# A change to a kernel

A Trainium2 kernel in raw Bass. Each change is traced through the code before it is run; then its result is given, and at the end why.

## The inputs

From the reference program:

~~~python
D_MODEL = 1024
BATCH = 1
SEQ = 256
DEPTH = 2
N_MEM = 256
D_FF = 2816
EPS = 1e-6
GLA_HEADS = 4
GLA_DK = D_MODEL // 2 // GLA_HEADS
GLA_DV = D_MODEL // GLA_HEADS
GLA_GATE_RANK = 16
GLA_GATE_TAU = 16.0
GLA_CHUNK = 64
MLA_HEADS = 8
MLA_Q_RANK = 384
MLA_KV_RANK = 256
MLA_NOPE = 128
MLA_ROPE = 64
MLA_DV = 128
ROPE_BASE = 10000.0
Q_BLOCK = 128
MEM_HEADS = 4
MEM_DH = 128
MEM_Q_WIDTH = MEM_HEADS * MEM_DH
MIX_WIDTH = D_MODEL + MEM_Q_WIDTH
GLA_WIDTHS = (GLA_HEADS * GLA_DK, GLA_HEADS * GLA_DK, GLA_HEADS * GLA_DV,
              GLA_GATE_RANK, GLA_HEADS * GLA_DV, MEM_Q_WIDTH)
GLA_IN = sum(GLA_WIDTHS)
GLA_SPLITS = tuple(int(c) for c in np.cumsum(GLA_WIDTHS)[:-1])
MLA_WIDTHS = (MLA_Q_RANK, MLA_KV_RANK, MLA_ROPE, MEM_Q_WIDTH)
MLA_IN = sum(MLA_WIDTHS)
MLA_SPLITS = tuple(int(c) for c in np.cumsum(MLA_WIDTHS)[:-1])
N_GLA = (DEPTH + 1) // 2
N_MLA = DEPTH // 2
HEAD_DIM = 64
N_TOK_HEADS = 12
N_KV_HEADS = 3
GQA_GROUP = N_TOK_HEADS // N_KV_HEADS
def setup_inputs(seed=0):
    out = dict(first_inputs(seed))
    for name, value in second_inputs(seed + 1).items():
        if name != "x":
            out[name + "_2"] = value
    return out
def setup_inputs(seed=0):
    import zlib
    import numpy as np
    out = dict(_drawn_inputs(seed))
    spreads = {}
    factors = {'ffn1_norm': 2.892,
     'ffn2_norm': 3.92,
     'mem_norm': 8.0,
     'memq_norm': 8.0,
     'memk_norm': 8.0,
     'gla_out_norm': 4.428,
     'mla_q_norm': 8.0,
     'mla_kv_norm': 7.179,
     'mla_qn_norm': 8.0,
     'mla_qr_norm': 8.0,
     'mla_kn_norm': 8.0,
     'mla_kr_norm': 8.0,
     'mem_norm_g_2': 6.487,
     'g_mix_post_2': 20.883,
     'attn_sink_2': 64.0,
     'qk_norm_g_2': 38.906,
     'g_ffn_pre_2': 10.334,
     'g_ffn_post_2': 22.27}
    for name, (base, spread) in spreads.items():
        noise = np.random.default_rng([zlib.crc32(name.encode()), seed]).standard_normal(out[name].shape)
        drawn = base * np.exp(spread * noise) if base else spread * noise
        out[name] = __import__('jax').numpy.asarray(drawn.astype(out[name].dtype))
    for name, factor in factors.items():
        out[name] = (out[name] * factor).astype(out[name].dtype)
    return out
~~~

## The kernel

This version passes the check below. Parts that the changes do not touch are left out, as marked.

~~~python
from contextlib import ExitStack
import numpy as np
import concourse.bass as bass
from concourse import mybir
ALU = mybir.AluOpType
ACT = mybir.ActivationFunctionType
F32 = mybir.dt.float32
F32R = mybir.dt.float32r
U32 = mybir.dt.uint32
AX_X = mybir.AxisListType.X
P = 128
S = 256
TT = S // P
# ... lines 14 to 19 left out
NB = 4
RAW, RING, LEAD = 3, 6, 3
GH, GDK, GDV, GC, GTAU, GRANK = 4, 128, 256, 64, 16.0, 16
MH, NOPE, ROPE, MDV, QR, KVR = 8, 128, 64, 128, 384, 256
XH, XD = 4, 128
CW = QR + KVR + ROPE
QH, KH, HD = 12, 3, 64
QW, KW, MW = QH * HD, KH * HD, 4 * HD
INW = QW + 2 * KW + MW
MASKED = -1e30
def rotation(pos, dims, theta):
    inv = (1.0 / theta ** (np.arange(0, dims, 2, dtype=np.float32) / np.float32(dims))).astype(np.float32)
    ang = pos.astype(np.float32)[:, None] * inv[None, :]
# ... lines 33 to 35 left out
def constants():
    pos = np.arange(S)
    q, k = pos[:, None], pos[None, :]
    cm, sm = rotation(pos, ROPE, 10000.0)
    ca, sa = rotation(pos, HD // 4, 500000.0)
    cr, sr = rotation(pos // 64, HD // 2, 10000.0)
    cc, sc = rotation(pos % 64, HD // 2, 10000.0)
    j, i = np.arange(P)[:, None] % GC, np.arange(GC)[None, :]
    parts = {
        "ident": np.eye(P),
        "causal": by_token(np.where(k <= q, 0.0, MASKED)),
        "band": by_token(np.where(np.abs(q - k) <= 128, 0.0, MASKED)),
        "carry": np.broadcast_to((pos % GC != 0)[None, :], (P, S)),
# ... lines 49 to 53 left out
    at, n = {}, 0
    for name, a in parts.items():
        at[name] = (n, n + a.shape[1])
        n += a.shape[1]
    return at, np.concatenate([np.asarray(a, np.float32) for a in parts.values()], 1)
# ... lines 59 to 62 left out
GAIN_AT = {}
# ... lines 64 to 68 left out
ROW_AT = {"qr": 0, "kr": 64, "qk": 128, "sink": 256}
ROW_W = 256 + QH
def statistics():
    s = []
    for i in range(2):
        s += [(f"mem{i}", "act", 2, D), (f"memk{i}", "dve", TT * XH, XD), (f"ffn1{i}", "act", 2, D),
              (f"mix{i}", "act", 2, D)]
        if i == 0:
            s += [("gla", "act", TT * GH, GDV), ("memq0", "dve", TT * XH, XD)]
        else:
            s += [("cq", "act", 2, QR), ("ckv", "act", 2, KVR), ("kr", "act", 2, ROPE),
                  ("qn", "dve", TT * MH, NOPE), ("qr", "dve", TT * MH, ROPE),
                  ("kn", "dve", TT * MH, NOPE), ("memq1", "dve", TT * XH, XD)]
        s += [(f"ffn2{i}", "act", 2, D)]
    s += [("mem2", "act", 2, D)]
    for b in range(2):
        s += [(f"pre{b}", "act", 2, D)]
        if b == 1:
            s += [("bqk", "dve", TT * (QH + KH), HD)]
        s += [(f"post{b}", "act", 2, D), (f"fpre{b}", "act", 2, D), (f"fpost{b}", "act", 2, D)]
    at, col, index = {}, 0, {"act": 0, "dve": 0}
    for n, (name, who, cols, mean) in enumerate(s):
        index[who] += 1
        at[name] = (n + 1, index[who], who, col, cols, mean)
        col += cols
    return at, col
STAT, STAT_W = statistics()
def model(s):
    for i in range(2):
# ... lines 98 to 105 left out
        s.out(12, "add")
# ... lines 107 to 116 left out
    def rows(self, m, per=1):
# ... lines 118 to 183 left out
def build(nc, units, x_in, mem_in, mem2_in, const_in, gain_in, row_in, alpha_in, post_in, out):
    NU = units.shape[0]
    with ExitStack() as ctx:
        def sb(name, shape, dt=F32):
            return ctx.enter_context(nc.sbuf_tensor(name, shape, dt))
        def sem(name):
            return ctx.enter_context(nc.semaphore(name))
        ps = ctx.enter_context(nc.psum_tensor("ps", [P, 8, 512], F32))
        ps_y = ps[:, 0:4, :].rearrange("p (t j) c -> p t (j c)", t=TT)
# ... lines 193 to 196 left out
        rows = sb("rows", [P, TT, D])
        junk = sb("junk", [P, D])
        act_hi = sb("act_hi", [P, 12, S], F32R)
        act_lo = sb("act_lo", [P, 12, S], F32R)
        sil = sb("sil", [P, 2, S])
        hid = sb("hid", [P, 2, S])
        hid_hi = sb("hid_hi", [P, 2, S], F32R)
        hid_lo = sb("hid_lo", [P, 2, S], F32R)
        arena = sb("arena", [P, 11264])
        prob = sb("prob", [P, NB, TT, S])
        probT = sb("probT", [P, 2, TT, S])
        kmT = sb("kmT", [P, 4, S])
        vm = sb("vm", [P, TT, 512])
        qm = sb("qm", [P, TT, 512])
        qmT = sb("qmT", [P, 4, S])
# ... lines 212 to 214 left out
        row = sb("row", [P, ROW_W])
        alpha = sb("alpha", [GRANK, 512])
        lowT = sb("lowT", [GRANK, S])
# ... lines 218 to 222 left out
        top = sb("top", [P, NB, TT])
        total = sb("total", [P, NB, TT])
        inv = sb("inv", [P, NB, TT])
        es = sb("es", [P, NB, TT])
        def c_(name):
            a, b = CONST_AT[name]
            return const[:, a:b]
        ident = c_("ident")
        def a_(at, n):
            return arena[:, at:at + n]
# ... lines 233 to 259 left out
        score_done = sem("score_done")
        top_ready = sem("top_ready")
        exp_done = sem("exp_done")
        prob_ready = sem("prob_ready")
        probT_done = sem("probT_done")
        probT_ready = sem("probT_ready")
        head_done = sem("head_done")
        head_hi = sem("head_hi")
        head_lo = sem("head_lo")
# ... lines 269 to 281 left out
        def arena3(at, t, n):
            return a_(at, t * n).rearrange("p (t n) -> p t n", t=t)
# ... lines 284 to 287 left out
        m_c = arena3(M_C, TT, CW)
        m_q = arena3(M_Q, TT, MH * (NOPE + ROPE))
        m_kv = arena3(M_Q, TT, MH * (NOPE + MDV))
        m_qnT, m_qrT, m_knT, m_krT = (arena3(M_QN, MH, S), arena3(M_QR, MH // 2, S), arena3(M_KN, MH, S),
                                      a_(M_KR, S))
        b_p, b_qT, b_kT = arena3(B_P, TT, INW), arena3(B_QT, QH // 2, S), arena3(B_KT, KH, S)
        b_kd = a_(B_KD, TT * KH * 2 * HD).rearrange("p (t k e d) -> p t k e d", t=TT, k=KH, e=2)
# ... lines 295 to 309 stand in the diff
                r, g = slice(64 * (h % 2), 64 * (h % 2) + 64), h // (QH // KH)
# ... lines 311 to 323 stand in the diff
            return [[src[:, t, k * width:(k + 1) * width] for t in range(TT)] for k in range(n)]
        @block.sync
        def _(sp):
            def load(u, slot, value=None):
                sp.dma_start(raw[:, slot, :], units[u]).then_inc(raw_landed[slot], 16)
            for u in range(RING):
                if u >= RAW:
# ... lines 331 to 343 left out
        def _(pool):
            nc.gpsimd.memset(minus_half[:], -0.5).then_inc(half_ready, 1)
            pool.wait_ge(half_ready, 1)
            class Stages:
                mems = posts = xs = 0
                done = set()
                def stats(self, *names):
                    for name in names:
                        n, index, who, col, cols, mean = STAT[name]
                        pool.wait_ge(ss_act if who == "act" else ss_dve, index)
                        nc.gpsimd.tensor_scalar(means[:, col:col + cols], sums[:, col:col + cols], 1.0 / mean, EPS,
                                                ALU.mult, ALU.add).then_inc(mean_ready, 1)
# ... lines 356 to 396 left out
        def _(act):
# ... lines 398 to 400 left out
            act.dma_start(row[:], row_in.partition_broadcast(P)).then_inc(params_landed, 16)
            act.dma_start(alpha[:], alpha_in).then_inc(params_landed, 16)
            class Stages:
                u = used = 0
                g = th = 0
                pd = xs = gu = hd = rs = jobs = mems = steps = 0
                junked = 0
                def step(self, ins):
                    ins.then_inc(act_step, 1)
                    self.steps += 1
                    act.wait_ge(act_step, self.steps)
# ... lines 412 to 424 left out
                def take_hi(self, gains, dst):
                    for pair in pairs(list(enumerate(gains))):
                        self.g += 1
                        act.wait_ge(turned, self.g)
                        for n, (k, col) in enumerate(pair):
                            src = ps[:, 6 + (self.g - 1) % 2, n * S:(n + 1) * S]
                            scale = 1.0 if col is None else gain[:, col:col + 1]
                            ins = nc.scalar.activation(act_hi[:, dst + k, :], src, ACT.Copy, scale=scale)
                        ins.then_inc(turn_hi, 1)
                def squares(self, name, src):
                    for t, s_ in enumerate(src):
                        n, col = STAT[name][1], STAT[name][3]
                        self.square(s_, sums[:, col + t:col + t + 1], t == len(src) - 1)
                def square(self, src, total_, last):
                    if self.junked:
                        act.wait_ge(junked, self.junked)
                    ins = nc.scalar.activation(junk[:, 0:src.shape[-1]], src, ACT.Square, accum_out=total_)
# ... lines 442 to 446 left out
                def norm(self, name, g, k, src=None):
                    if src is None:
                        src = x
# ... lines 450 to 453 left out
                    self.squares(name, [src[:, t, :] for t in range(TT)])
                    at = GAIN_AT[g] + k
                    self.take_hi(range(at, at + KD), 0)
# ... lines 457 to 478 left out
                def ffn(self, name, g, k, end):
                    self.norm(name, g, k)
                    def chunk(c, i, i2, base, used):
                        act.wait_ge(unit_used, i * RING + used)
                        nc.scalar.activation(sil[:, c % 2, :], ps[:, 4 + c % 2, 0:S], ACT.Silu).then_inc(sil_ready, 1)
                        act.wait_ge(hid_ready, base + 1 + i2)
# ... lines 485 to 519 left out
                def gla(self):
                    self.split(9)
                    self.projected(9)
                    nc.scalar.activation(a_(G_Q, 1024), ps[:, 0:2, :].rearrange("p a b -> p (a b)"), ACT.Copy,
                                         scale=GDK ** -0.5).then_inc(evac_act, 1)
                    act.wait_ge(gla_dve, 2)
                    self.step(nc.scalar.activation(a_(G_B, 1024), a_(G_A, 1024), ACT.Abs))
                    self.step(nc.scalar.activation(a_(G_B, 1024), a_(G_B, 1024), ACT.Exp, scale=-1.0))
# ... lines 528 to 531 left out
                    nc.scalar.activation(decay[:], last, ACT.Exp, scale=1 / GTAU)
                    for dst, src, sc in ((G_QI, G_A, 1), (G_KJ, G_A, -1), (G_QX, G_B, 1), (G_KD, G_C, 1)):
                        nc.scalar.activation(a_(dst, 1024), a_(src, 1024), ACT.Exp,
                                             scale=sc / GTAU).then_inc(gla_act, 1)
# ... lines 536 to 548 left out
                    at = GAIN_AT["gla_out_norm"]
                    self.take_hi([at + k % 2 for k in range(KD)], 0)
                def pd_dve(self):
                    return EVAC_DVE_GLA
                def mla(self):
# ... lines 554 to 558 left out
                    self.squares("kr", [m_c[:, t, QR + KVR:] for t in range(TT)])
                    self.project(4, [(0, 512, qm)], 512)
                    self.take_hi([GAIN_AT["mla_q_norm"] + k for k in range(3)]
                                 + [GAIN_AT["mla_kv_norm"] + k for k in range(2)], 0)
                    self.project(3, [(0, 1024, m_q[:, :, 0:1024])], 1024)
                    self.project(2, [(0, 512, m_q[:, :, 1024:1536])], 512)
                    self.g += 4 + 2 + 1
# ... lines 566 to 585 stand in the diff
                                       else prob[:, j % NB, t, :])
# ... lines 587 to 606 stand in the diff
        @block.vector
        def _(dve):
            V = nc.vector
            class Stages:
                u = used = g = th = ea = xs = gu = jobs = rr = steps = posts = 0
                def step(self, ins):
                    ins.then_inc(dve_step, 1)
                    self.steps += 1
                    dve.wait_ge(dve_step, self.steps)
# ... lines 616 to 627 left out
                def take_lo(self, gains, dst):
                    for pair in pairs(list(enumerate(gains))):
# ... lines 630 to 632 left out
                        for n, (k, col) in enumerate(pair):
                            src = ps[:, 6 + (self.g - 1) % 2, n * S:(n + 1) * S]
                            ins = V.scalar_tensor_tensor(out=act_lo[:, dst + k, :], in0=src,
                                                         scalar=gain[:, col:col + 1],
                                                         in1=act_hi[:, dst + k, :].bitcast(F32),
                                                         op0=ALU.mult, op1=ALU.subtract)
                        ins.then_inc(turn_taken, 1)
                def take(self, dsts):
                    for pair in pairs(dsts):
                        self.g += 1
                        dve.wait_ge(turned, self.g)
                        for n, (d, col) in enumerate(pair):
                            src = ps[:, 6 + (self.g - 1) % 2, n * S:(n + 1) * S]
                            if col is None:
                                ins = V.tensor_copy(d, src)
                            else:
                                ins = V.tensor_scalar(d, src, gain[:, col:col + 1], None, ALU.mult)
                        ins.then_inc(turn_taken, 1)
                def scaled(self, name, src):
                    n, _, _, col, _, _ = STAT[name]
                    dve.wait_ge(rstd_ready, n)
                    for t in range(TT):
                        V.tensor_scalar(rows[:, t, 0:src.shape[-1]], src[:, t, :], rstd[:, col + t:col + t + 1], None,
                                        ALU.mult).then_inc(rows_ready, 1)
                def norm(self, name, g, k, src=None):
                    self.scaled(name, x if src is None else src)
                    at = GAIN_AT[g] + k
                    self.take_lo(range(at, at + KD), 0)
# ... lines 661 to 667 left out
                def square_sums(self, name, src, heads, width, tmp):
                    n, _, _, col, cols, _ = STAT[name]
                    for t in range(TT):
                        d = tmp[:, t, 0:heads * width].rearrange("p (h w) -> p h w", h=heads)
                        self.step(V.tensor_tensor(d, src[:, t], src[:, t], ALU.mult))
                        ins = V.tensor_reduce(sums[:, col + t * heads:col + (t + 1) * heads], d, AX_X, ALU.add)
                    ins.then_inc(ss_dve, 1)
                def scale_heads(self, name, src, dst, heads, width):
                    n, _, _, col, cols, _ = STAT[name]
                    dve.wait_ge(rstd_ready, n)
                    for t in range(TT):
                        r = rstd[:, col + t * heads:col + (t + 1) * heads].unsqueeze(2).to_broadcast([P, heads, width])
                        ins = V.tensor_tensor(dst[:, t], src[:, t], r, ALU.mult)
                    return ins
                def memory(self, i):
# ... lines 683 to 688 left out
                    k4 = km.rearrange("p t (h d) -> p t h d", h=XH)
                    self.square_sums(f"memk{i}", k4, XH, XD, rows)
                    self.scale_heads(f"memk{i}", k4, k4, XH, XD).then_inc(rows_ready, 1)
                    self.take([(kmT[:, h, :], GAIN_AT["memk_norm"] + i) for h in range(XH)])
# ... lines 693 to 697 left out
                def ffn(self, name, g, k, end):
                    self.norm(name, g, k)
                    def hidden(c, i2, base):
                        dve.wait_ge(sil_ready, base + 1 + i2)
                        V.tensor_tensor(hid[:, c % 2, :], sil[:, c % 2, :], ps[:, 4 + c % 2, S:2 * S],
                                        ALU.mult).then_inc(hid_ready, 1)
                    def low(c, i2, base):
                        dve.wait_ge(hid_hi_ready, base + 1 + i2)
# ... lines 706 to 737 left out
                def end(self, end):
# ... lines 739 to 741 left out
                    if end.startswith(("post", "fpost")):
# ... lines 743 to 746 left out
                        for t in range(TT):
                            ins = V.scalar_tensor_tensor(out=rows[:, t, :], in0=ps_y[:, t, :],
                                                         scalar=rstd[:, col + t:col + t + 1], in1=gpost[:],
                                                         op0=ALU.mult, op1=ALU.mult)
                        ins.then_inc(evac_dve, 1)
                        self.ea_dve_wait()
                        ins = V.tensor_tensor(x[:], x[:], rows[:], ALU.add)
                    else:
                        ins = V.scalar_tensor_tensor(out=x[:], in0=ps_y, scalar=0.5 if end == "half" else 1.0,
                                                     in1=x[:], op0=ALU.mult, op1=ALU.add)
# ... lines 757 to 762 left out
                def ea_dve_wait(self):
                    self.step(V.nop() if False else V.memset(inv[:, 0, 0:1], 0.0))
# ... lines 765 to 768 left out
                def gla(self):
                    self.split(9)
                    self.projected(9)
                    V.tensor_copy(lowT[:], ps[0:GRANK, 4, 0:S]).then_inc(gla_dve, 1)
                    V.tensor_copy(a_(G_K, 1024), ps[:, 2:4, :].rearrange("p a b -> p (a b)")).then_inc(evac_dve, 1)
                    self.ea += 1
                    dve.wait_ge(gla_pe, 1)
                    at = GAIN_AT["gla_b_alpha"]
                    for h in range(GH):
                        ins = V.tensor_scalar(a_(G_A + h * S, S), ps[:, 4 + h // 2, (h % 2) * S:(h % 2 + 1) * S],
                                              gain[:, at + h:at + h + 1], None, ALU.add)
# ... lines 780 to 782 left out
                    self.step(V.scalar_tensor_tensor(out=a_(G_A, 1024), in0=a_(G_A, 1024), scalar=0.0,
                                                     in1=a_(G_B, 1024), op0=ALU.min, op1=ALU.subtract))
                    for h in range(GH):
                        ins = V.tensor_tensor_scan(a_(G_B + h * S, S), c_("carry"), a_(G_A + h * S, S), 0.0,
                                                   ALU.mult, ALU.add)
                    self.step(ins)
# ... lines 789 to 796 left out
                    for n, (dst, src) in enumerate(((G_QI, G_Q), (G_KJ, G_K), (G_QX, G_Q), (G_KD, G_K))):
                        dve.wait_ge(gla_act, 2 + n)
                        V.tensor_tensor(a_(dst, 1024), a_(dst, 1024), a_(src, 1024), ALU.mult).then_inc(gla_dve, 1)
# ... lines 800 to 803 left out
                    self.step(V.memset(a_(G_S, 512), 0.0))
                    dve.wait_ge(gla_pe, 2)
                    mask = c_("tril").bitcast(U32).unsqueeze(1).to_broadcast([P, 8, GC])
                    V.copy_predicated(a_(G_S, 512).rearrange("p (m i) -> p m i", i=GC), mask,
                                      ps[:, 5, :].rearrange("p (m i) -> p m i", i=GC)).then_inc(gla_dve, 1)
                    for t in range(TT):
                        self.g += 1
                        dve.wait_ge(turned, self.g)
                        V.tensor_copy(g_kdT[:, t].rearrange("p h d -> p (h d)"),
                                      ps[:, 6 + (self.g - 1) % 2, :]).then_inc(turn_taken, 1)
                    u4 = ps[:, 4:6, :].rearrange("p a (b v) -> p (a b) v", v=GDV)
                    for n in range(3):
                        dve.wait_ge(gla_pe, 3 + n)
                        for h in range(GH):
                            if n == 0:
                                ins = V.tensor_copy(g_state[:, h, 0, :], u4[:, h, :])
                            else:
                                ins = V.scalar_tensor_tensor(out=g_state[:, h, n, :], in0=g_state[:, h, n - 1, :],
                                                             scalar=decay[:, 4 * h + n:4 * h + n + 1],
                                                             in1=u4[:, h, :], op0=ALU.mult, op1=ALU.add)
# ... lines 824 to 830 left out
                    for t in range(TT):
                        for h in range(GH):
                            w = slice(h * GDV, (h + 1) * GDV)
                            ins = V.scalar_tensor_tensor(out=rows[:, t, w], in0=ps_y[:, t, w],
                                                         scalar=rstd[:, col + t * GH + h:col + t * GH + h + 1],
                                                         in1=g_r[:, t, w], op0=ALU.mult, op1=ALU.mult)
                        ins.then_inc(rows_ready, 1)
                    at = GAIN_AT["gla_out_norm"]
                    self.take_lo([at + k % 2 for k in range(KD)], 0)
                def memory_heads(self, i):
                    q4 = qm[:].rearrange("p t (h d) -> p t h d", h=XH)
# ... lines 842 to 848 stand in the diff
                    c_2, d_ = (rows[:, 1, k * 512:k * 512 + n].rearrange("p (h c) -> p h c", h=heads) for k in range(2))
                    cb, sb_ = (y.unsqueeze(1).to_broadcast([P, heads, half]) for y in (cos, sin))
                    V.tensor_tensor(a, v[:, :, 0, :], cb, ALU.mult)
                    V.tensor_tensor(b, v[:, :, 1, :], sb_, ALU.mult)
                    V.tensor_tensor(c_2, v[:, :, 0, :], sb_, ALU.mult)
                    self.step(V.tensor_tensor(d_, v[:, :, 1, :], cb, ALU.mult))
                    V.tensor_tensor(v[:, :, 0, :], a, b, ALU.subtract)
                    self.step(V.tensor_tensor(v[:, :, 1, :], c_2, d_, ALU.add))
                def mla(self):
                    self.project(8, [(0, CW, m_c)], CW)
                    self.project(4, [(0, 512, qm)], 512)
                    for name, a, b in (("cq", 0, QR), ("ckv", QR, QR + KVR)):
                        n, _, _, col, _, _ = STAT[name]
                        dve.wait_ge(rstd_ready, n)
                        for t in range(TT):
                            ins = V.tensor_scalar(rows[:, t, a:b], m_c[:, t, a:b], rstd[:, col + t:col + t + 1],
                                                  None, ALU.mult)
# ... lines 866 to 872 left out
                    qn, qr = q4[:, :, :, 0:NOPE], q4[:, :, :, NOPE:]
                    self.square_sums("qn", qn, MH, NOPE, rows)
                    self.square_sums("qr", qr, MH, ROPE, rows)
                    self.scale_heads("qn", qn, qn, MH, NOPE).then_inc(rows_ready, 1)
                    self.step(self.scale_heads("qr", qr, qr, MH, ROPE))
                    kr = m_c[:, :, QR + KVR:]
                    n, _, _, col, _, _ = STAT["kr"]
                    for t in range(TT):
                        g = row[:, ROW_AT["qr"]:ROW_AT["qr"] + ROPE].unsqueeze(1).to_broadcast([P, MH, ROPE])
                        V.tensor_tensor(qr[:, t], qr[:, t], g, ALU.mult)
                        self.step(V.scalar_tensor_tensor(out=kr[:, t], in0=kr[:, t],
                                                         scalar=rstd[:, col + t:col + t + 1],
                                                         in1=row[:, ROW_AT["kr"]:ROW_AT["kr"] + ROPE],
                                                         op0=ALU.mult, op1=ALU.mult))
                        cos, sin = (c_(k)[:, t * 32:(t + 1) * 32] for k in ("cos_m", "sin_m"))
# ... lines 888 to 892 left out
                        ins = V.tensor_copy(m_c[:, t, 512:640].rearrange("p (e w) -> p e w", e=2),
                                            kr[:, t].unsqueeze(1).to_broadcast([P, 2, ROPE]))
                    self.step(ins)
                    V.tensor_copy(m_c[:, 1, 0:512], rows[:, 1, 0:512]).then_inc(rows_ready, 1)
                    self.take([(m_qnT[:, h, :], GAIN_AT["mla_qn_norm"]) for h in range(MH)])
                    self.take([(m_qrT[:, h, :], None) for h in range(MH // 2)])
                    self.take([(m_krT, None)])
                    self.project(2, [(0, 1024, m_kv[:, :, 0:1024])], 1024)
                    self.project(2, [(0, 1024, m_kv[:, :, 1024:2048])], 1024)
                    dve.wait_ge(evac_act, self.ea)
                    kn = m_kv.rearrange("p t (h w) -> p t h w", h=MH)[:, :, :, 0:NOPE]
# ... lines 904 to 910 stand in the diff
                    dve.wait_ge(evac_act, self.ea)
                    H = QH + KH
                    qk = b_p[:, :, 0:H * HD].rearrange("p t (h w) -> p t h w", h=H)
                    if b == 1:
                        self.square_sums("bqk", qk, H, HD, rows)
                        self.step(self.scale_heads("bqk", qk, qk, H, HD))
                        for t in range(TT):
                            for h0, h1, at in ((0, QH, 0), (QH, H, HD)):
                                g = row[:, ROW_AT["qk"] + at:ROW_AT["qk"] + at + HD].unsqueeze(1)
                                ins = V.tensor_tensor(qk[:, t, h0:h1], qk[:, t, h0:h1],
                                                      g.to_broadcast([P, h1 - h0, HD]), ALU.mult)
                        self.step(ins)
                    for t in range(TT):
                        if b == 0:
                            w = HD // 8
                            self.rotate(qk[:, t, :, 0:2 * w].rearrange("p h (e c) -> p h e c", e=2), H, w,
                                        *(c_(k)[:, t * w:(t + 1) * w] for k in ("cos_a", "sin_a")))
                        else:
                            for s in range(2):
                                self.rotate(qk[:, t, :, 32 * s:32 * s + 32].rearrange("p h (e c) -> p h e c", e=2),
                                            H, 16, *(c_(k)[:, t * 32 + 16 * s:t * 32 + 16 * s + 16]
                                                     for k in ("cos_b", "sin_b")))
                    for t in range(TT):
                        ins = V.tensor_copy(b_kd[:, t], qk[:, t, QH:H].unsqueeze(2).to_broadcast([P, KH, 2, HD]))
                    ins.then_inc(rows_ready, 1)
# ... lines 936 to 947 stand in the diff
                                                          ALU.add))
                            self.step(V.reciprocal(inv[:, j % NB, :], total[:, j % NB, :]))
                            for t in range(TT):
# ... lines 951 to 978 stand in the diff
            model(Stages())
        @block.tensor
        def _(pe):
            T = nc.tensor
            class Stages:
                u = g = pd = ea = ed = xs = gu = jobs = rr = 0
# ... lines 985 to 996 left out
                def turn(self, tiles):
                    for pair in pairs(tiles):
# ... lines 999 to 1001 left out
                        for n, tile in enumerate(pair):
                            for t in range(TT):
                                at = n * S + t * P
                                ins = T.transpose(ps[:, 6 + (self.g - 1) % 2, at:at + P], tile[t], ident)
# ... lines 1006 to 1011 left out
                def norm(self, name, g, k, src=None):
                    self.ready_rows(2)
                    self.turn(turn_tiles(rows, KD))
                def project(self, n_kt, width, per=1, kt0=0):
# ... lines 1016 to 1018 left out
                    for k in range(n_kt):
# ... lines 1020 to 1023 left out
                        for t in range(TT):
                            tok = slice(t * P, (t + 1) * P)
                            hi, lo = act_hi[:, kt0 + k, tok], act_lo[:, kt0 + k, tok]
                            for a_part, w_part, s0, s1 in ((hi, whi, True, False), (hi, wlo, False, False),
                                                           (lo, whi, False, True)):
                                for j, (a, b) in enumerate(pieces):
                                    ins = T.matmul(ps[:, 2 * t + j, 0:b - a], a_part,
# ... lines 1031 to 1034 left out
                def memory(self, i):
# ... lines 1036 to 1041 left out
                    self.turn(turn_tiles(km, XH))
# ... lines 1043 to 1052 left out
                def ffn(self, name, g, k_, end):
# ... lines 1054 to 1056 left out
                    def columns(slot, out_, last_inc=None):
                        for k in range(KD):
                            w = slice(k * P, (k + 1) * P)
                            T.matmul(out_, whi[:, slot, w], act_hi[:, k, :], start=k == 0, stop=False)
                            T.matmul(out_, whi[:, slot, w], act_lo[:, k, :], start=False, stop=False)
                            ins = T.matmul(out_, wlo[:, slot, w], act_hi[:, k, :], start=False, stop=k == KD - 1)
                        return ins
                    def gate_up(c, slots, i, waits):
                        for n, slot in enumerate(slots):
                            pe.wait_ge(lo_ready, waits[n] + i * RING)
                            columns(slot, ps[:, 4 + c % 2, n * S:(n + 1) * S]).then_inc(unit_used, 1)
                    def down(c, slot, i, wait, base, first=False, last=False):
                        pe.wait_ge(hid_lo_ready, base + i * 2)
                        pe.wait_ge(lo_ready, wait + i * RING)
                        for t in range(TT):
                            tok = slice(t * P, (t + 1) * P)
                            for h_part, w_part, s0, s1 in ((hid_hi, whi, True, False), (hid_hi, wlo, False, False),
                                                           (hid_lo, whi, False, True)):
                                for j in range(2):
                                    ins = T.matmul(ps[:, 2 * t + j, :], h_part[:, c % 2, tok],
# ... lines 1077 to 1097 left out
                def out(self, n, end):
                    pe.wait_ge(head_lo, self.jobs)
                    self.project(n, 1024)
                    self.xs += 1
                    if end != "add":
                        self.ed += 1
                def gla(self):
                    self.banks_free()
                    self.all_taken()
                    for m in range(2 * GH + 1):
                        slot = self.unit()
                        out_ = ps[:, m // 2, (m % 2) * S:(m % 2 + 1) * S]
                        for k in range(KD):
                            w = slice(k * P, (k + 1) * P)
                            T.matmul(out_, whi[:, slot, w], act_hi[:, k, :], start=k == 0, stop=False)
                            T.matmul(out_, whi[:, slot, w], act_lo[:, k, :], start=False, stop=False)
                            ins = T.matmul(out_, wlo[:, slot, w], act_hi[:, k, :], start=False, stop=k == KD - 1)
# ... lines 1115 to 1117 left out
                    for h in range(GH):
                        ins = T.matmul(ps[:, 4 + h // 2, (h % 2) * S:(h % 2 + 1) * S], alpha[:, h * P:(h + 1) * P],
# ... lines 1120 to 1123 left out
                    qi, kj, qx, kd = (arena3(g, GH, S) for g in (G_QI, G_KJ, G_QX, G_KD))
                    pe.wait_ge(gla_dve, 5)
                    for h in range(GH):
                        for t in range(TT):
                            for e in range(2):
                                i0 = t * P + e * GC
                                at = (h * TT + t) * GC
                                ins = T.matmul(ps[e * GC:(e + 1) * GC, 5, at:at + GC], kj[:, h, i0:i0 + GC],
# ... lines 1132 to 1134 left out
                    for t in range(TT):
                        self.g += 1
                        pe.wait_ge(turn_taken, self.g - 2)
                        for h in range(GH):
                            ins = T.transpose(ps[:, 6 + (self.g - 1) % 2, h * P:(h + 1) * P],
# ... lines 1140 to 1143 left out
                    for n in range(3):
# ... lines 1145 to 1147 left out
                        for h in range(GH):
                            ins = T.matmul(ps[:, 4 + h // 2, (h % 2) * GDV:(h % 2 + 1) * GDV], g_kdT[rows_, t, h, :],
# ... lines 1150 to 1157 left out
                    for t in range(TT):
                        for h in range(GH):
                            for e in range(2):
# ... lines 1161 to 1163 left out
                                ins = T.matmul(o, g_sT[r, h, t, :], g_v[r, t, h * GDV:(h + 1) * GDV],
                                               start=True, stop=n == 0)
                                if n > 0:
                                    ins = T.matmul(o, qx[:, h, n * GC:(n + 1) * GC], g_state[:, h, n - 1, :],
                                                   start=False, stop=True)
                    ins.then_inc(gla_pe, 1)
                    self.ready_rows(2)
                    self.turn(turn_tiles(rows, KD))
# ... lines 1172 to 1178 stand in the diff
                    self.project(KD, 512, 2)
                    self.evacs(1, 1)
                    self.ready_rows(1)
                    self.turn(turn_tiles(rows, 5))
                    self.project(3, 1024)
                    self.evacs(1, 1)
                    self.project(3, 512, 2)
                    self.evacs(1, 1)
                    self.ready_rows(1)
                    self.turn([[m_q[:, t, h * 192:h * 192 + NOPE] for t in range(TT)] for h in range(MH)])
                    self.ready_rows(1)
                    self.turn(turn_tiles(m_c, 4))
                    self.turn([[m_c[:, t, 512:640] for t in range(TT)]])
                    self.project(2, 1024, kt0=3)
                    self.evacs(1, 1)
                    self.project(2, 1024, kt0=3)
# ... lines 1195 to 1201 stand in the diff
                    self.project(KD, INW - 1024, 2)
                    self.evacs(1, 1)
                    self.ready_rows(1)
                    self.turn(turn_tiles(b_p, QH // 2))
# ... lines 1206 to 1217 stand in the diff
                                pe.wait_ge(exp_done, base + j - NB + 1)
                            for t in range(TT):
                                for m, (q, k) in enumerate(job["parts"]):
# ... lines 1221 to 1228 stand in the diff
                            for k in range(TT):
                                for t in range(TT):
# ... lines 1231 to 1244 stand in the diff
            model(Stages())
XS = 10
EVAC_DVE_GLA = 5
EVAC_DVE_C = 7
EVAC_ACT_GLA = 2
def kernel(**inputs):
    import concourse.bacc as _bacc
# ... lines 1252 to 1257 left out
    for name, cols in GAINS:
        gains.append(w[name].reshape(cols, P).T)
    const = constants()[1]
    rows = np.concatenate([w["mla_qr_norm"].ravel(), w["mla_kr_norm"].ravel(), w["qk_norm_g_2"].ravel(),
                           w["attn_sink_2"].ravel()])[None]
# ... lines 1263 to 1276 left out
    return np.ascontiguousarray(got.transpose(1, 0, 2)).reshape(1, S, D)
~~~

## The check

Each version is built for the chip and then run in the instruction-level simulator with its race detector on. The run must end, and the outputs must be finite and agree with the reference within bounds. A version can fail by a data race, a semaphore race, a deadlock, NaN or inf, wrong values, a read of memory that it has not written, or a refusal by the build. The simulator fills memory that was never written with NaN and refuses most reads of bytes that still belong to an earlier tile.

## Change 1, to the kernel above

~~~diff
--- before.py
+++ after.py
@@ -295,15 +295,16 @@
         mem_rows, km = arena3(A_MEM, TT, D), arena3(A_KM, TT, 512)
         def memory_jobs(i):
             return [dict(parts=[(qmT[:, h, :], kmT[:, h, :])], v=[vm[:, t, h * XD:(h + 1) * XD] for t in range(TT)],
-                         rows=(0, XD), kt=8 + h, mask=None, sink=None) for h in range(XH)], XD ** -0.5
+                         rows=(0, XD), kt=8 + h, mask=None, sink=None, scale=XD ** -0.5) for h in range(XH)]
         def mla_jobs():
             jobs = []
             for h in range(MH):
                 r = slice(64 * (h % 2), 64 * (h % 2) + 64)
                 v = [m_kv[:, t, h * 256 + NOPE:(h + 1) * 256] for t in range(TT)]
                 jobs.append(dict(parts=[(m_qnT[:, h, :], m_knT[:, h, :]), (m_qrT[r, h // 2, :], m_krT[r, :])],
-                                 v=v, rows=(0, MDV), kt=h, mask=c_("causal"), sink=None))
-            return jobs, (NOPE + ROPE) ** -0.5
+                                 v=v, rows=(0, MDV), kt=h, mask=c_("causal"), sink=None,
+                                 scale=(NOPE + ROPE) ** -0.5))
+            return jobs
         def gqa_jobs(b):
             jobs = []
             for h in range(QH):
@@ -311,13 +312,16 @@
                 v = [b_p[:, t, QW + KW + g * HD:QW + KW + (g + 1) * HD] for t in range(TT)]
                 jobs.append(dict(parts=[(b_qT[r, h // 2, :], b_kT[r, g, :])], v=v, rows=(r.start, HD), kt=h // 2,
                                  mask=c_("band") if b == 0 else None,
-                                 sink=row[:, ROW_AT["sink"] + h:ROW_AT["sink"] + h + 1] if b == 0 else None))
+                                 sink=row[:, ROW_AT["sink"] + h:ROW_AT["sink"] + h + 1] if b == 0 else None,
+                                 scale=HD ** -0.5))
             for h in range(4):
                 r = slice(64 * (h % 2), 64 * (h % 2) + 64)
                 v = [vm[:, t, b * 256 + h * HD:b * 256 + (h + 1) * HD] for t in range(TT)]
                 jobs.append(dict(parts=[(qmT[r, h // 2, :], kmT[r, 2 * b + h // 2, :])], v=v, rows=(r.start, HD),
-                                 kt=QH // 2 + h // 2, mask=None, sink=None))
-            return jobs, HD ** -0.5
+                                 kt=QH // 2 + h // 2, mask=None, sink=None, scale=HD ** -0.5))
+            return jobs
+        def head_out(j, a, m):
+            return ps[a:a + m, 6 + j % 2, 0:S]
         def pairs(tiles):
             return [tiles[n:n + 2] for n in range(0, len(tiles), 2)]
         def turn_tiles(src, n, width=P):
@@ -566,20 +570,20 @@
                     self.project(2, [(0, 1024, m_kv[:, :, 0:1024])], 1024)
                     self.project(2, [(0, 1024, m_kv[:, :, 1024:2048])], 1024)
                     self.g += 4
-                    self.attention(*mla_jobs())
+                    self.attention(mla_jobs())
                 def memory_heads(self, i):
                     self.g += 2
-                    self.attention(*memory_jobs(i))
+                    self.attention(memory_jobs(i))
                 def gqa(self, b):
                     self.project(8, [(0, 1024, b_p[:, :, 0:1024])], 1024)
                     self.project(4, [(0, INW - 1024, b_p[:, :, 1024:INW])], INW - 1024)
                     self.g += 3 + 2 + 1
-                    self.attention(*gqa_jobs(b))
-                def attention(self, jobs, scale):
+                    self.attention(gqa_jobs(b))
+                def attention(self, jobs):
                     n, base = len(jobs), self.jobs
-                    for s in range(n + 3):
-                        if s < n:
-                            j, job = s, jobs[s]
+                    for s in range(n + 5):
+                        if 1 <= s <= n:
+                            j, job = s - 1, jobs[s - 1]
                             act.wait_ge(top_ready, base + j + 1)
                             for t in range(TT):
                                 src = (ps[:, j % NB, t * S:(t + 1) * S] if job["mask"] is None
@@ -587,20 +591,20 @@
                                 if job["sink"] is not None:
                                     nc.scalar.activation(es[:, j % NB, t:t + 1], job["sink"], ACT.Exp,
                                                          bias=top[:, j % NB, t:t + 1])
-                                ins = nc.scalar.activation(prob[:, j % NB, t, :], src, ACT.Exp, scale=scale,
+                                ins = nc.scalar.activation(prob[:, j % NB, t, :], src, ACT.Exp, scale=job["scale"],
                                                            bias=top[:, j % NB, t:t + 1],
                                                            accum_out=total[:, j % NB, t:t + 1])
                             ins.then_inc(exp_done, 1)
-                        if 2 <= s < n + 2:
-                            j = s - 2
+                        if 4 <= s < n + 4:
+                            j = s - 4
                             act.wait_ge(probT_done, base + j + 1)
                             nc.scalar.activation(probT[:, j % 2, :, :].rearrange("p k q -> p (k q)"),
                                                  ps[:, 4 + j % 2, :], ACT.Copy).then_inc(probT_ready, 1)
-                        if s >= 3:
-                            j, job = s - 3, jobs[s - 3]
+                        if s >= 5:
+                            j, job = s - 5, jobs[s - 5]
                             a, m = job["rows"]
                             act.wait_ge(head_done, base + j + 1)
-                            nc.scalar.activation(act_hi[a:a + m, job["kt"], :], ps[a:a + m, 6 + j % 2, 0:S],
+                            nc.scalar.activation(act_hi[a:a + m, job["kt"], :], head_out(j, a, m),
                                                  ACT.Copy).then_inc(head_hi, 1)
                     self.jobs += n
             model(Stages())
@@ -842,7 +846,7 @@
                     self.square_sums(f"memq{i}", q4, XH, XD, rows)
                     self.scale_heads(f"memq{i}", q4, q4, XH, XD).then_inc(rows_ready, 1)
                     self.take([(qmT[:, h, :], GAIN_AT["memq_norm"] + i) for h in range(XH)])
-                    self.attention(*memory_jobs(i))
+                    self.attention(memory_jobs(i))
                 def rotate(self, v, heads, half, cos, sin):
                     n = heads * half
                     a, b = (rows[:, 0, k * 512:k * 512 + n].rearrange("p (h c) -> p h c", h=heads) for k in range(2))
@@ -904,7 +908,7 @@
                     self.square_sums("kn", kn, MH, NOPE, rows)
                     self.scale_heads("kn", kn, kn, MH, NOPE).then_inc(rows_ready, 1)
                     self.take([(m_knT[:, h, :], GAIN_AT["mla_kn_norm"]) for h in range(MH)])
-                    self.attention(*mla_jobs())
+                    self.attention(mla_jobs())
                 def gqa(self, b):
                     self.project(8, [(0, 1024, b_p[:, :, 0:1024])], 1024)
                     self.project(4, [(0, INW - 1024, b_p[:, :, 1024:INW])], INW - 1024)
@@ -936,12 +940,31 @@
                     self.take([(b_qT[:, k, :], None) for k in range(QH // 2)])
                     self.take([(b_kT[:, k, :], None) for k in range(KH)])
                     self.take([(qmT[:, k, :], None) for k in range(2)])
-                    self.attention(*gqa_jobs(b))
-                def attention(self, jobs, scale):
+                    self.attention(gqa_jobs(b))
+                def attention(self, jobs):
                     n, base = len(jobs), self.jobs
-                    for s in range(n + 3):
-                        if 1 <= s <= n:
-                            j, job = s - 1, jobs[s - 1]
+                    for s in range(n + 5):
+                        if s < n:
+                            j, job = s, jobs[s]
+                            dve.wait_ge(score_done, base + j + 1)
+                            src = ps[:, j % NB, :].rearrange("p (t k) -> p t k", t=TT)
+                            if job["mask"] is not None:
+                                if j >= NB:
+                                    dve.wait_ge(probT_done, base + j - NB + 1)
+                                mask = job["mask"].rearrange("p (t k) -> p t k", t=TT)
+                                self.step(V.tensor_tensor(prob[:, j % NB], src, mask, ALU.add))
+                                src = prob[:, j % NB]
+                            self.step(V.tensor_reduce(inv[:, j % NB, :], src, AX_X, ALU.max))
+                            if job["sink"] is None:
+                                V.tensor_scalar(top[:, j % NB, :], inv[:, j % NB, :], -job["scale"], None,
+                                                ALU.mult).then_inc(top_ready, 1)
+                            else:
+                                self.step(V.tensor_scalar(inv[:, j % NB, :], inv[:, j % NB, :], job["scale"], job["sink"],
+                                                          ALU.mult, ALU.max))
+                                V.tensor_scalar(top[:, j % NB, :], inv[:, j % NB, :], -1.0, None,
+                                                ALU.mult).then_inc(top_ready, 1)
+                        if 2 <= s < n + 2:
+                            j, job = s - 2, jobs[s - 2]
                             dve.wait_ge(exp_done, base + j + 1)
                             if job["sink"] is not None:
                                 self.step(V.tensor_tensor(total[:, j % NB, :], total[:, j % NB, :], es[:, j % NB, :],
@@ -951,28 +974,11 @@
                                 ins = V.tensor_scalar(prob[:, j % NB, t, :], prob[:, j % NB, t, :],
                                                       inv[:, j % NB, t:t + 1], None, ALU.mult)
                             ins.then_inc(prob_ready, 1)
-                        if s < n:
-                            j, job = s, jobs[s]
-                            dve.wait_ge(score_done, base + j + 1)
-                            src = ps[:, j % NB, :].rearrange("p (t k) -> p t k", t=TT)
-                            if job["mask"] is not None:
-                                mask = job["mask"].rearrange("p (t k) -> p t k", t=TT)
-                                self.step(V.tensor_tensor(prob[:, j % NB], src, mask, ALU.add))
-                                src = prob[:, j % NB]
-                            self.step(V.tensor_reduce(inv[:, j % NB, :], src, AX_X, ALU.max))
-                            if job["sink"] is None:
-                                V.tensor_scalar(top[:, j % NB, :], inv[:, j % NB, :], -scale, None,
-                                                ALU.mult).then_inc(top_ready, 1)
-                            else:
-                                self.step(V.tensor_scalar(inv[:, j % NB, :], inv[:, j % NB, :], scale, job["sink"],
-                                                          ALU.mult, ALU.max))
-                                V.tensor_scalar(top[:, j % NB, :], inv[:, j % NB, :], -1.0, None,
-                                                ALU.mult).then_inc(top_ready, 1)
-                        if s >= 3:
-                            j, job = s - 3, jobs[s - 3]
+                        if s >= 5:
+                            j, job = s - 5, jobs[s - 5]
                             a, m = job["rows"]
                             dve.wait_ge(head_hi, base + j + 1)
-                            V.tensor_tensor(act_lo[a:a + m, job["kt"], :], ps[a:a + m, 6 + j % 2, 0:S],
+                            V.tensor_tensor(act_lo[a:a + m, job["kt"], :], head_out(j, a, m),
                                             act_hi[a:a + m, job["kt"], :].bitcast(F32),
                                             ALU.subtract).then_inc(head_lo, 1)
                     self.jobs += n
@@ -1172,7 +1178,7 @@
                 def memory_heads(self, i):
                     self.ready_rows(1)
                     self.turn(turn_tiles(qm, XH))
-                    self.attention(*memory_jobs(i))
+                    self.attention(memory_jobs(i))
                 def mla(self):
                     self.project(KD, CW)
                     self.evacs(1, 1)
@@ -1195,7 +1201,7 @@
                     self.evacs(1, 1)
                     self.ready_rows(1)
                     self.turn([[m_kv[:, t, h * 256:h * 256 + NOPE] for t in range(TT)] for h in range(MH)])
-                    self.attention(*mla_jobs())
+                    self.attention(mla_jobs())
                 def gqa(self, b):
                     self.project(KD, 1024)
                     self.evacs(1, 1)
@@ -1206,12 +1212,12 @@
                     self.turn([[b_kd[:, t, k].rearrange("p e d -> p (e d)") for t in range(TT)] for k in range(KH)])
                     self.turn([[b_p[:, t, QW + 2 * KW + k * P:QW + 2 * KW + (k + 1) * P] for t in range(TT)]
                                for k in range(2)])
-                    self.attention(*gqa_jobs(b))
-                def attention(self, jobs, scale):
+                    self.attention(gqa_jobs(b))
+                def attention(self, jobs):
                     n, base = len(jobs), self.jobs
                     self.banks_free()
                     self.all_taken()
-                    for s in range(n + 3):
+                    for s in range(n + 4):
                         if s < n:
                             j, job = s, jobs[s]
                             if j >= NB:
@@ -1221,8 +1227,8 @@
                                     ins = T.matmul(ps[:, j % NB, t * S:(t + 1) * S], q[:, t * P:(t + 1) * P], k,
                                                    start=m == 0, stop=m == len(job["parts"]) - 1)
                             ins.then_inc(score_done, 1)
-                        if 2 <= s < n + 2:
-                            j = s - 2
+                        if 3 <= s < n + 3:
+                            j = s - 3
                             pe.wait_ge(prob_ready, base + j + 1)
                             if j >= 2:
                                 pe.wait_ge(probT_ready, base + j - 1)
@@ -1231,14 +1237,14 @@
                                     ins = T.transpose(ps[:, 4 + j % 2, k * S + t * P:k * S + (t + 1) * P],
                                                       prob[:, j % NB, t, k * P:(k + 1) * P], ident)
                             ins.then_inc(probT_done, 1)
-                        if s >= 3:
-                            j, job = s - 3, jobs[s - 3]
+                        if s >= 4:
+                            j, job = s - 4, jobs[s - 4]
                             pe.wait_ge(probT_ready, base + j + 1)
                             if j >= 2:
                                 pe.wait_ge(head_lo, base + j - 1)
                             a, m = job["rows"]
                             for k in range(TT):
-                                ins = T.matmul(ps[a:a + m, 6 + j % 2, 0:S], job["v"][k], probT[:, j % 2, k, :],
+                                ins = T.matmul(head_out(j, a, m), job["v"][k], probT[:, j % 2, k, :],
                                                start=k == 0, stop=k == TT - 1)
                             ins.then_inc(head_done, 1)
                     self.jobs += n
~~~

### Trace

1. Hunks in order.
- `memory_jobs`, `mla_jobs`, `gqa_jobs`: `scale` moves into each job with the same values; `head_out(j, a, m)` names `ps[a:a + m, 6 + j % 2, 0:S]`.
- ScalarE: loop to n+5; Exp for j = s-1, `probT` copy for j = s-4, `act_hi` copy for j = s-5.
- VectorE: loop to n+5; max stage for j = s now comes before normalise for j = s-2; new wait on `probT_done`; `act_lo` for j = s-5. Touches `prob`, `inv`, `top`, `total`, `es` (NB = 4 slots).
- TensorE: loop to n+4; scores j = s (banks 0-3), transposes j = s-3 (banks 4-5), head matmuls j = s-4 (banks 6-7).
- Call sites drop the `*`.

2. Names: PE S(j), T(j), H(j); ScalarE E(j), C(j), Hi(j); VectorE M(j), N(j), Lo(j). Program orders:
- PE step s: S(s), T(s-3), H(s-4).
- ScalarE step s: E(s-1), C(s-4), Hi(s-5).
- VectorE step s: M(s), N(s-2), Lo(s-5).

The last trips cover j = n-1 everywhere: PE s = n+3 gives H(n-1); ScalarE and VectorE s = n+4 give Hi(n-1), Lo(n-1). Each semaphore gains n per call, so `base` stays aligned. No operand changes engine, memory or shape.

3. Is there a wait cycle? Waits with base 0, written as producer step and position:
- S(4), PE step 4, needs `exp_done` ≥ 1: E(0), ScalarE step 1, behind M(0).
- M(4) needs `score_done` ≥ 5 and, when masked, `probT_done` ≥ 1: T(0), PE step 3, behind N(0), VectorE step 2.
- T(2), PE step 5, needs `prob_ready` ≥ 3 (N(2), VectorE step 4) and `probT_ready` ≥ 1 (C(0), ScalarE step 4, behind E(3), which needs M(3)).
- H(j), PE step j+4, needs C(j), ScalarE step j+4. C(j) needs T(j) from PE step j+3 and stands behind E(j+3), which needs M(j+3), which needs S(j+3) and T(j-1). All come from earlier PE steps.
- H(2), PE step 6, needs `head_lo` ≥ 1: Lo(0), VectorE step 5, behind M(5) (S(5), T(1)), N(3) (E(3)) and Hi(0), ScalarE step 5, behind C(1) (T(1), PE step 4) and H(0), PE step 4.
- Lo(j) at VectorE step j+5 follows M(j+5), which needs S(j+5), the first item of PE step j+5; PE reaches it after H(j), needing Lo(j-2).

Every wait points to an earlier step or an earlier position; the tail for n = 4, 8 and 16 only drops stages. No cycle forms.

4. Score banks `ps[:, j % NB]`. S(4) overwrites bank 0 after `pe.wait_ge(exp_done, base + j - NB + 1)`. E(0) waited `top_ready` ≥ 1, raised after the stepped reads of M(0), so VectorE's and ScalarE's reads of bank 0 are both finished. The Trainium skill, "PSUM — Partial Sum Buffer", counts two engines reading one bank and quadrant together as a collision; here E(j) reads only after M(j) has signalled, and N(j) does not touch PSUM.

5. `prob` slot reuse. Does a writer of slot 0 for job 4 overtake T(0), which reads it?
- Masked: M(4) writes it, after the new `dve.wait_ge(probT_done, base + j - NB + 1)` = 1. Closed by that line.
- Unmasked: E(4) writes it at ScalarE step 5. At step 4, C(0) executed `act.wait_ge(probT_done, base + j + 1)` = 1, so T(0) is complete, and T(0) waited for N(0). In general E(j+4), step j+5, follows C(j), step j+4.
- Mixed list, `gqa_jobs(0)`: jobs 12-15 are unmasked and use the second path; E(12) follows C(8).
- `probT_done` is raised by the last transpose only; the Trainium skill, "TensorE: Matmul & The Clock Gate", states that matmuls complete in program order, so that covers all four.

6. `total` and `es` slots. E(4) writes `total[:, 0]` and `es[:, 0]`; N(0) read them (sink add, `reciprocal`). The chain is N(0) → `prob_ready` → T(0) → `probT_done` → C(0)'s wait → E(4). Both readers are stepped before the multiply that raises `prob_ready`, so the chain holds.

7. `top` slot. M(4) writes `top[:, 0, :]`, read as bias by E(0). M(4) waits `score_done` ≥ 5, and S(4) waited `exp_done` ≥ 1. The sink Exp is issued before the last Exp on the same FIFO queue; N(0) also waited `exp_done` at VectorE step 2.

8. `inv` slot, the place most changed by the swap. Slot j % 4 holds first the maximum (M(j)), then the reciprocal (N(j)). Step 2 runs M(2) on slot 2 and N(0) on slot 0; step 4 runs M(4) on slot 0 and N(2) on slot 2; slots differ by two within a step.
- M(j)'s unstepped `top` write reads `inv`; N(j)'s reciprocal overwrites it after `exp_done` ≥ j+1, which lies behind `top_ready` ≥ j+1.
- N(0)'s multiplies read `inv[:, 0]` and M(4)'s reduce rewrites it. Masked jobs have the `probT_done` wait, behind `prob_ready`. For unmasked jobs (jobs 12-15 of b = 0, all of b = 1), M(4) waits `score_done` ≥ 5; S(4) stands after T(0) in PE order, and PE passed `pe.wait_ge(prob_ready, 1)` at step 3 before issuing it. That wait closes the write-after-read.

9. Banks 4-5 and `probT`. T(2) overwrites bank 4 after `probT_ready` ≥ 1, that is C(0). C(2), ScalarE step 6, overwrites `probT[:, 0]`, read by H(0). Hi(0) at ScalarE step 5 executed `act.wait_ge(head_done, 1)` before it. On a middle trip C(7), step 11, follows Hi(5), step 10. On the last, n = 16, C(15) at step 19 follows Hi(13) at step 18. The margin is one step and it holds.

10. Banks 6-7. H(2) waits `head_lo` ≥ 1; Lo(0) waited `head_hi` ≥ 1, so ScalarE's read and VectorE's read of bank 6 are serial and both precede the rewrite. `start=k == 0` opens each group, and no other group is open in that bank, since H(j) finishes its two matmuls in one block.

11. Across calls. No j ≥ NB guard applies to the first four jobs of the next call. PE starts with `banks_free()` and `all_taken()`, whose bodies are left out. From printed lines: ScalarE ends a call with waits on `probT_done` and `head_done` ≥ base+n, and VectorE ends with `head_hi` ≥ base+n, so every T, H and Hi of the old call is complete before a new M or E. The new S(0) lies after H(n-1), which is behind E(n-1). New T(0) follows `probT_ready` ≥ base+n, and new H(0) is behind new N(0), issued after Lo(n-1) with stepped instructions between; the intervening turns wait on `rows_ready` from VectorE.

12. Scales. The four GQA memory jobs had `HD ** -0.5` from the shared return and keep it; XD and NOPE+ROPE scales are unchanged. The arithmetic per job is the same.

13. Weighing. No cycle, no uncovered reuse and no changed value appeared. The riskiest new accesses are M(j+4)'s write of `prob` (closed by the new `probT_done` wait), C(j+2)'s write of `probT` (closed by Hi(j)'s `head_done` wait) and the `inv` rewrite (closed through PE's `prob_ready` wait). The version should pass.

Verdict before the run: it passes the check (chance of passing: 88 in 100).

### Result

The version passed the check.

## Why change 1 passed

A near version failed with a data race:

~~~text
PsumBankConflict: PSUM bank conflict (core 0): PE WRITE(ps) and the earlier DVE READ(ps) both use PSUM bank 6, partitions 0-31, and nothing orders them: the earlier instruction is DVE instruction #276 and engine PE is only synchronized with DVE instructions through #275.
Prior Instruction I-2327 : DVE TensorTensor wait:S[head_hi]>=1 out=[dt.float32r@act_lo_set+2048:[[3072, 128], [1, 256]]] in=[dt.float32@ps_set+3072:[[4096, 128], [1, 256]], dt.float32@act_hi_set+2048:[[3072, 128], [1, 256]]] op=AluOpType.subtract  update:S[head_lo]++1
[cut]
~~~

From that version to this one:

~~~diff
--- before.py
+++ after.py
@@ -322,6 +322,5 @@
             return jobs
         def head_out(j, a, m):
-            at = (j // 2 % 2) * S
-            return ps[a:a + m, 6 + j % 2, at:at + S]
+            return ps[a:a + m, 6 + j % 2, 0:S]
         def pairs(tiles):
             return [tiles[n:n + 2] for n in range(0, len(tiles), 2)]
@@ -945,5 +944,5 @@
                 def attention(self, jobs):
                     n, base = len(jobs), self.jobs
-                    for s in range(n + 6):
+                    for s in range(n + 5):
                         if s < n:
                             j, job = s, jobs[s]
@@ -976,6 +975,6 @@
                                                       inv[:, j % NB, t:t + 1], None, ALU.mult)
                             ins.then_inc(prob_ready, 1)
-                        if s >= 6:
-                            j, job = s - 6, jobs[s - 6]
+                        if s >= 5:
+                            j, job = s - 5, jobs[s - 5]
                             a, m = job["rows"]
                             dve.wait_ge(head_hi, base + j + 1)
@@ -1242,6 +1241,6 @@
                             j, job = s - 4, jobs[s - 4]
                             pe.wait_ge(probT_ready, base + j + 1)
-                            if j >= 4:
-                                pe.wait_ge(head_lo, base + j - 3)
+                            if j >= 2:
+                                pe.wait_ge(head_lo, base + j - 1)
                             a, m = job["rows"]
                             for k in range(TT):
~~~

The exposed place is the reuse of banks 6 and 7: `head_out` gives jobs j and j+2 the same bank. TensorE's `if j >= 2: pe.wait_ge(head_lo, base + j - 1)` holds job 2's matmuls until VectorE's subtract of job 0 has raised `head_lo` to 1. VectorE reaches that subtract at its step 5, and TensorE needs it at step 6, so no cycle forms.

The near version put job 2 in columns 256 to 511 of bank 6 and waited only for `j >= 4`. The message's I-2327 waits on `head_hi>=1`, reads `ps_set+3072` (6 × 512, bank 6, column 0) and writes `act_lo_set+2048` (8 × 256, `kt=8`). That is job 0 of the first `memory_jobs` call, which has four jobs, so the guard never fired.

The PE write is cut from the message; it is likely job 2's head matmul. That fits "through #275": job 3's transposes, just ahead on TensorE, wait on `prob_ready` from the multiply issued directly before the subtract.

The rule comes from the Trainium skill, "PSUM — Partial Sum Buffer": two engines in one bank and quadrant collide even at different addresses. The message agrees. On the chip this version is not run.

The trace in hindsight. Step 10 decided it: job 2's matmuls wait for `head_lo` ≥ 1, and step 3 showed that this wait closes no cycle. Step 10 treated the wait as guarding a rewrite of the same bytes; the near run shows it is needed for disjoint columns of the bank too. Step 13 left this access out of its list of riskiest ones. Step 11 rested on left-out lines (`banks_free`, `all_taken`, the waits of `turn` and `ready_rows`), and step 7 on ScalarE queue order for the sink Exp. The pass settles both for the simulator only.

To carry over. When a change restages a pipeline whose TensorE outputs rotate through two PSUM banks, compute the bank of jobs j and j+2 and check that TensorE waits for the last ScalarE or VectorE read of that bank and quadrant. Separate columns in one bank do not replace that wait.
